# Transformer block mixing short convolution, sparse attention and retention, then feed-forward

A Trainium2 kernel in Tile, and a series of changes to it. Each change is traced through the code, then its result is given.

Weights stream through `Item` objects: `load` brings raw tiles in on the sync queue, `split` makes a high and a low float32r part on ScalarE and VectorE, and `consume` runs the matmuls, for most items the three-term ones of `mm3`. PSUM is shared as three `mm` banks and five `aux` banks. In the head, `head_square` squares the input, `head_rstd` sums the squares against `ones`, and `spread` turns the per-token factor `rs0` into `rstd` for all partitions. Attention and retention are generators that `stream` advances between weight items, and their gated outputs are summed before the `mix` projection and the feed-forward part. Tile derives the semaphores from the order in which the code reads and writes each tile, and a tag's slots are reused once the earlier tile's readers are done.

## The inputs

The reference program's inputs, by name, type and shape:

~~~text
x: float32 [1, 256, 1024]
attn_norm_w: float32 [1, 1024]
w_in: float32 [1, 1024, 11824]
ret_norm_w: float32 [1, 1024]
w_ret_out: float32 [1, 1024, 1024]
sc_conv_w: float32 [1, 3, 1024]
w_sc_out: float32 [1, 1024, 1024]
nsa_cmp_pos: float32 [1, 2, 32, 64]
nsa_cmp_w1: float32 [1, 2, 2048, 256]
nsa_cmp_w2: float32 [1, 2, 256, 64]
w_nsa_out: float32 [1, 1024, 1024]
w_mix_out: float32 [1, 1024, 1024]
ffn_norm_w: float32 [1, 1024]
w_ffn_up: float32 [1, 1024, 5632]
ffn_conv_w: float32 [1, 3, 5632]
w_ffn_down: float32 [1, 2816, 1024]
final_norm_w: float32 [1024]
~~~

## The kernel

This version passes the check below. Parts that the changes do not touch are left out, as marked.

~~~python
import math
from contextlib import ExitStack
import numpy as np
import concourse.bass as bass
import concourse.tile as tile
from concourse import mybir
from concourse._compat import with_exitstack
from concourse.masks import make_identity
F32 = mybir.dt.float32
F32R = mybir.dt.float32r
AF = mybir.ActivationFunctionType
OP = mybir.AluOpType
AX = mybir.AxisListType
PSUM = bass.MemoryType.PSUM
S = 256
D = 1024
KB = 8
NEG = -1e30
BIG = 3.0e38
EPS = 1e-6
NF = 22
RQ, RK, RV, RG = 0, 512, 1024, 2048
SB, SC, SX, NQ = 3072, 4096, 5120, 6144
KC, VC, KS, VS, KW, VW = 7168, 7424, 7680, 7936, 8192, 8448
NG, MG = 8704, 8752
CV_ATT, CV_RET, CV_FFN, CV_SC, CV_FC, CV_POS, CV_W2K, CV_W2V = 0, 8, 16, 24, 48, 180, 212, 468
CV_N = 596
CM_Z, CM_T, CM_C0, CM_C1, CM_ANY, CM_BLK, CM_SEL = 0, 128, 384, 400, 416, 418, 422
CM_N = 486
# ... lines 30 to 42 left out
_ORDER = _schedule()
_INDEX = {k: i for i, k in enumerate(_ORDER)}
@with_exitstack
def kernel_body(
# ... lines 47 to 51 left out
    wv: bass.AP,
    cv: bass.AP,
    fin: bass.AP,
    cm: bass.AP,
    rc: bass.AP,
    out: bass.AP,
):
    nc = tc.nc
    V, A, T, G = nc.vector, nc.scalar, nc.tensor, nc.gpsimd
    def f32(ap):
        return ap.bitcast(F32)
    def pool(name, **kw):
        return tc.tile_pool(name=name, bufs=1, reuse_waits="tile", **kw)
    keep = ctx.enter_context(pool("keep"))
    wpool = ctx.enter_context(pool("wpool"))
    psum = ctx.enter_context(tc.tile_pool(name="psum", bufs=1, space=PSUM))
    mix_es = ctx.enter_context(ExitStack())
    def bank(tag):
        t = psum.tile([128, 512], F32, tag=tag, name=f"ps_{tag}", bufs=3 if tag == "mm" else 5)
        return t
    ident = keep.tile([128, 128], F32, name="ident")
    cvt = keep.tile([128, CV_N], F32, name="cvt")
    cmt = keep.tile([128, CM_N], F32, name="cmt")
    mhalf = keep.tile([128, 2], F32, name="mhalf")
    rethalf = keep.tile([128, 8], F32, name="rethalf")
    RAWB, SPB = 4, 5
    def ring(p, nb):
        def get():
            return [p.tile([128, 1024], F32R, tag=n, name=n, bufs=nb) for n in ("whi", "wlo")]
        return [get] * nb
    splitters, count = ring(wpool, SPB), [0]
    class Item:
        def __init__(self, srcs, consume, pull=0):
            self.srcs, self.consume, self.pull = srcs, consume, pull
            self.raw, self.parts = [], []
        def load(self):
            for ap, n in self.srcs:
                r = wpool.tile([128, 1024], F32, tag="raw", name="raw", bufs=RAWB)
                nc.sync.dma_start(r[:, :n], ap)
                self.raw.append(r)
        def split(self):
            for (ap, n), r in zip(self.srcs, self.raw):
                hi, lo = splitters[count[0] % len(splitters)]()
                count[0] += 1
                A.copy(hi[:, :n], r[:, :n])
                V.tensor_sub(lo[:, :n], r[:, :n], f32(hi[:, :n]))
                self.parts.append((hi, lo))
    def halves(name, i):
        w = wp[_INDEX[(name, i)]]
        return [(w[:, 0:1024], 1024), (w[:, 1024:2048], 1024)]
    def then(it, f, before=False):
        old = it.consume
        def go(parts):
            if before:
                f()
            old(parts)
            if not before:
                f()
        it.consume = go
        return it
    def piece(name, i, consume, **kw):
        return Item(halves(name, i), consume, **kw)
    def mm(o, l, r, start, stop):
        T.matmul(o, l, r, start=start, stop=stop, skip_group_check=True)
    def mm3(o, l, r, start, stop):
        (lh, ll), (rh, rl) = l, r
        mm(o, lh, rh, start, False)
        mm(o, lh, rl, False, False)
        mm(o, ll, rh, False, stop)
    pending = []
    def later(f):
        pending.append(f)
    def stream(items, gen=None, la=2, ls=1):
        n = len(items)
        for i in range(-la, n):
            if 0 <= i + la < n and not items[i + la].raw:
                items[i + la].load()
            if 0 <= i + ls < n and not items[i + ls].parts:
                items[i + ls].split()
            if i < 0:
# ... lines 132 to 137 left out
            for _ in range(items[i].pull):
                if gen is not None:
                    next(gen, None)
    def f_consume(act, evac, kmajor=False):
        def go(parts):
            ah, al = act() if callable(act) else act
            ps = bank("mm")
            order = [(b, k) for k in range(KB) for b in range(2)] if kmajor else [(b, k) for b in range(2) for k in range(KB)]
            for n, (b, k) in enumerate(order):
                hi, lo = parts[b]
                c = slice(k * 128, (k + 1) * 128)
                o = ps[:, b * 256 : (b + 1) * 256]
                start = n == 0 if kmajor else k == 0
                mm3(o, (hi[:, c], lo[:, c]), (ah[:, k, :], al[:, k, :]), start, k == KB - 1)
            evac(ps)
        return go
    def t_pair(name, i0, act, evac, **kw):
        ah, al = act
        st = {}
        def go(half):
            def run(parts):
                for t in range(2):
                    if half == 0:
                        st[t] = bank("mm")
                    for q, (hi, lo) in enumerate(parts):
                        for kk in range(2):
                            k = half * 4 + q * 2 + kk
                            c = slice(kk * 512, (kk + 1) * 512)
                            a = slice(t * 128, (t + 1) * 128)
                            mm3(st[t], (ah[:, k, a], al[:, k, a]), (hi[:, c], lo[:, c]), k == 0, k == KB - 1)
                    if half == 1:
                        evac(t, st[t])
            return run
        return [piece(name, i0, go(0), **kw), piece(name, i0 + 1, go(1), **kw)]
    yp = mix_es.enter_context(pool("yp"))
    hT = [yp.tile([128, KB, S], F32R, tag=n, name=n) for n in ("hTh", "hTl")]
    M = []
    rstd = yp.tile([128, S], F32, name="rstd")
    ones = yp.tile([128, 128], F32, name="ones")
    xT_s = yp.tile([128, KB, S], F32, tag="ysch", name="xT_s")
    xw = [yp.tile([128, KB, S], F32R, tag=n, name=n) for n in ("ynsah", "ynsal")]
    sq = yp.tile([128, KB, S], F32, tag="yscl", name="sq")
    attn_w = yp.tile([128, KB], F32, name="attn_w")
    nc.scalar.dma_start(attn_w, cv[:, CV_ATT : CV_ATT + KB])
    V.memset(mhalf, -0.5)
    warm = yp.tile([128, 2], F32, name="warm")
    A.activation(warm, mhalf, AF.Exp)
    V.memset(ones, 1.0)
    make_identity(nc, ident)
    def attw(k):
        return attn_w[:, k : k + 1]
    def head_load(c):
        nc.sync.dma_start(xT_s[:, 2 * c : 2 * c + 2, :], xT[:, 2 * c : 2 * c + 2, :])
    def head_chunk(c):
        for k in range(2 * c, 2 * c + 2):
            A.activation(xw[0][:, k, :], xT_s[:, k, :], AF.Copy, scale=attw(k))
            V.scalar_tensor_tensor(
                xw[1][:, k, :], xT_s[:, k, :], attw(k), f32(xw[0][:, k, :]), op0=OP.mult, op1=OP.subtract
            )
    def head_square(c):
        cs = slice(2 * c, 2 * c + 2)
        A.activation(sq[:, cs, :], xT_s[:, cs, :], AF.Square)
    def row_rstd(ps, rs):
        V.tensor_scalar(rs, ps, 1.0 / D, EPS, op0=OP.mult, op1=OP.add)
        G.tensor_tensor(rs, rs, mhalf, op=OP.pow)
    def spread(rs, tmp, dst):
        pb = bank("aux")
        for t in range(2):
            c = slice(t * 128, (t + 1) * 128)
            V.tensor_scalar(tmp[:, c], ident, rs[:, t : t + 1], None, op0=OP.mult)
            mm(pb[:, c], ones, tmp[:, c], True, True)
        V.tensor_copy(dst, pb[:, 0:S])
    rs0 = yp.tile([128, 2], F32, name="rs0")
    def head_rstd():
        ps = bank("aux")
        for t in range(2):
            for k in range(KB):
                mm(ps[:, t : t + 1], sq[:, k, t * 128 : (t + 1) * 128], ones[:, 0:1], k == 0, k == KB - 1)
        row_rstd(ps[:, 0:2], rs0)
        spread(rs0, sq[:, 1, :], rstd)
    def head_h():
        for k in range(KB):
            V.scalar_tensor_tensor(xT_s[:, k, :], xT_s[:, k, :], attw(k), rstd, op0=OP.mult, op1=OP.mult)
            if k % 2 == 1:
                c = slice(k - 1, k + 1)
                A.copy(hT[0][:, c, :], xT_s[:, c, :])
                V.tensor_sub(hT[1][:, c, :], xT_s[:, c, :], f32(hT[0][:, c, :]))
    att_es = ExitStack()
    at = att_es.enter_context(pool("at"))
    kd = [at.tile([128, 4, 528], F32R, name=n) for n in ("kdh", "kdl")]
    vz = at.tile([128, 2, 2, 4, 128], F32R, name="vz")
    vbd = at.tile([128, 4, 4, 128], F32R, name="vbd")
    sg = at.tile([128, 2, 48], F32, name="sg")
    KCOL = {("ks", 1): 0, ("ks", 0): 128, ("kw", 0): 272, ("kw", 1): 400}
    sc_tmp = att_es.enter_context(pool("sc_tmp"))
    cp_es = ExitStack()
    cp = cp_es.enter_context(pool("cp"))
    splitters += [lambda: (lambda z: (z[:, 0, :], z[:, 1, :]))(yp.tile([128, 2, 1024], F32R, tag="m", name="w_m"))]
    blk = {}
    def cmp_raw_evac(kv):
        def evac(ps):
            p4 = ps.rearrange("p (b t) -> p b t", b=2)
            d = cp.tile([128, 4, S], F32, tag="dd", name="dd", bufs=2)
            dv = d.rearrange("p (b two) t -> p b two t", two=2)
            for par in range(2):
                r = slice(par * 64, par * 64 + 64)
                V.tensor_tensor(dv[0:64, :, par, :], p4[r], rstd[r].unsqueeze(1).to_broadcast([64, 2, S]), op=OP.mult)
            nc.scalar.dma_start(d[64:128, :, 0 : S - 1], d[0:64, :, 1:S])
            bb = cp.tile([128, 16, 2, 4, 16], F32R, tag="bb", name="bb", bufs=2)
            G.memset(f32(bb), 0.0)
            pos = cvt[:, CV_POS + 16 * kv : CV_POS + 16 * kv + 16]
            A.copy(bb[:, :, 0, 0, 15], pos)
            V.tensor_sub(bb[:, :, 1, 0, 15], pos, f32(bb[:, :, 0, 0, 15]))
            d5 = d.rearrange("p g (c l two) -> p l g c two", two=2, l=8)
            for i in range(2):
                src = d5[:, :, :, i : i + 15, 0]
                hi, lo = (bb[:, 8 * i : 8 * i + 8, x, :, 0:15] for x in range(2))
                A.copy(hi, src)
                V.tensor_sub(lo, src, f32(hi))
            blk[kv] = bb.rearrange("p l s g c -> p l (s g c)")
        return evac
    def key_evac(name):
        def evac(ps):
            p4 = ps.rearrange("p (b t) -> p b t", b=2)
            for par in range(2):
                r = slice(par * 64, par * 64 + 64)
                o = slice(64 - par * 64, 128 - par * 64)
                kv4 = [k.rearrange("p (b two) t -> p b two t", two=2) for k in kd]
                for t in range(2):
                    c = KCOL[(name, t)]
                    src = p4[r, :, t * 128 : (t + 1) * 128]
                    dst = [k[r, :, par, c : c + 128] for k in kv4]
                    A.copy(dst[0], src)
                    V.tensor_sub(dst[1], src, f32(dst[0]))
                c = min(KCOL[(name, t)] for t in range(2))
                for k in kv4:
                    nc.gpsimd.dma_start(k[o, :, par, c : c + 256], k[r, :, par, c : c + 256])
        return evac
    hid = {}
    def w1_consume(kv, half):
        def go(parts):
            if half == 0:
                hid[kv] = bank("aux")
            ps = hid[kv][:, 0:256]
            for q, (hi, lo) in enumerate(parts):
                for l in range(4):
                    lp = half * 8 + q * 4 + l
                    c = slice(l * 256, (l + 1) * 256)
                    mm(ps, blk[kv][:, lp, :], hi[:, c], lp == 0, False)
                    mm(ps, blk[kv][:, lp, :], lo[:, c], False, lp == 15)
            if half == 1:
                compress_act(kv, ps)
        return go
    def compress_act(kv, ps):
        zr = cp.tile([128, 256], F32, tag="zr", name="zr", bufs=1)
        A.copy(zr, ps)
        later(lambda: compress_gelu(kv, zr))
    def compress_gelu(kv, zr):
        a = math.sqrt(2.0 / math.pi)
        pz = bank("aux")
        z = pz[0:64, 0:256]
        mm(z, cmt[:, CM_SEL : CM_SEL + 64], zr, True, True)
        s1 = cp.tile([64, 256], F32, tag="s1", name="s1", bufs=2)
        A.activation(s1, z, AF.Square)
        V.tensor_scalar(s1, s1, 0.044715, 1.0, op0=OP.mult, op1=OP.add)
        V.tensor_mul(s1, s1, z)
        A.activation(s1, s1, AF.Tanh, scale=a)
        V.scalar_tensor_tensor(s1, s1, 1.0, z, op0=OP.add, op1=OP.mult)
        later(lambda: compress_out(kv, s1))
    def compress_out(kv, th):
# ... lines 308 to 310 left out
        ht = cp.tile([128, 2, 64], F32, tag="ht", name="ht", bufs=2)
# ... lines 312 to 314 left out
        else:
            hr = cp.tile([128, 2, 4, 8, 16], F32, tag="dd", name="hr", bufs=2)
# ... lines 317 to 320 left out
    def compress_k(ht):
        pk = bank("aux")
        for n in range(2):
            w = cvt[:, CV_W2K + 128 * n : CV_W2K + 128 * n + 128]
            mm(pk[:, 0:64], w, ht[:, n, :], n == 0, n == 1)
        pkv = pk[:, 0:64].rearrange("p (g c) -> p g c", g=4)
        A.copy(kd[0][:, :, 256:272], pkv)
        V.tensor_sub(kd[1][:, :, 256:272], pkv, f32(kd[0][:, :, 256:272]))
    def compress_v(hr):
# ... lines 330 to 334 left out
        vf = cp.tile([128, 4, 4, 64], F32, tag="dd", name="vf", bufs=2)
# ... lines 336 to 341 left out
    def vv_evac(t, br, ps):
        rs = rs0[:, t : t + 1]
        pv = ps[:, 0:256].rearrange("p (g d) -> p g d", g=4)
        hi, lo = vz[:, t, br, :, 0:64], vz[:, t, br, :, 64:128]
        A.activation(hi, pv, AF.Copy, scale=rs)
        V.scalar_tensor_tensor(lo, pv, rs, f32(hi), op0=OP.mult, op1=OP.subtract)
    def vv_items():
        st = {}
        def go(ks, off):
            def run(parts):
                if ks[0] == 0:
                    st["a"] = [bank("mm"), bank("mm")]
                    st["w"] = bank("mm")
                for k in ks:
                    hi, lo = parts[k - off]
                    for t in range(2):
                        a = slice(t * 128, (t + 1) * 128)
                        l = (xw[0][:, k, a], xw[1][:, k, a])
                        mm3(st["a"][t][:, 0:304], l, (hi[:, 0:304], lo[:, 0:304]), k == 0, k == 7)
                        mm3(
                            st["w"][:, t * 256 : t * 256 + 256],
                            l,
                            (hi[:, 304:560], lo[:, 304:560]),
                            k == 0 and t == 0,
                            k == 7,
                        )
                if ks[-1] == 7:
                    for t in range(2):
                        vv_evac(t, 0, st["a"][t])
                        A.activation(sg[:, t, :], st["a"][t][:, 256:304], AF.Tanh, scale=rsh[:, t : t + 1])
                        V.tensor_scalar(sg[:, t, :], sg[:, t, :], 1.0, 0.5, op0=OP.add, op1=OP.mult)
                    for t in range(2):
                        vv_evac(t, 1, st["w"][:, t * 256 : t * 256 + 256])
                    cg = sg[:, 0, :].rearrange("p (h b) -> p h b", b=3)[:, :, 0:1]
                    V.tensor_scalar(cg, cg, cmt[:, CM_ANY : CM_ANY + 1], None, op0=OP.mult)
            return run
# ... lines 378 to 384 left out
    def q_evac(g):
        def evac(ps):
            p4 = ps.rearrange("p (b t) -> p b t", b=2)
            qs = at.tile([128, 2, 2, S], F32R, tag="qs", name="qs", bufs=2)
            for par in range(2):
                r = slice(par * 64, par * 64 + 64)
                o = slice((1 - par) * 64, (1 - par) * 64 + 64)
                A.mul(qs[r, par], p4[r], 0.125)
                V.scalar_tensor_tensor(qs[o, par], p4[r], 0.125, f32(qs[r, par]), op0=OP.mult, op1=OP.subtract)
            qs_t[g] = qs
        return evac
    def soft_step(u, t, pr):
# ... lines 397 to 399 left out
        p = aw.tile([128, 528 if t else 272], F32, tag=f"P{t}", name=f"P{t}", bufs=4)
        st = aw.tile([128, 3], F32, tag="st", name="st", bufs=6)
        sm = aw.tile([128, 3], F32, tag="sm", name="sm", bufs=6)
        gv = sg.rearrange("p t (g a b r) -> p t g b a r", g=4, a=2, b=2)
        u["P"][(t, pr)] = p
        if t == 0:
            b0 = bank("aux")
            mm(b0[:, 0:272], lw, kd[0][:, g, 128:400], True, False)
            mm(b0[:, 0:272], lw, kd[1][:, g, 128:400], False, True)
            regs = [
                (0, b0[:, 128:144], 128, 16, CM_C0),
# ... lines 411 to 413 left out
        else:
            b0, b1 = bank("aux"), bank("aux")
            mm(b0[:, 0:272], lw, kd[0][:, g, 0:272], True, False)
            mm(b0[:, 0:272], lw, kd[1][:, g, 0:272], False, True)
            mm(b1[:, 0:256], lw, kd[0][:, g, 272:528], True, False)
            mm(b1[:, 0:256], lw, kd[1][:, g, 272:528], False, True)
            regs = [
                (0, b0[:, 256:272], 256, 16, CM_C1),
# ... lines 422 to 424 left out
        for r, src, c, n, mk in regs:
            V.tensor_tensor_reduce(
                p[:, c : c + n], src, cmt[:, mk : mk + n], -1.0, BIG, OP.add, OP.min, st[:, r : r + 1]
            )
        for r, src, c, n, mk in regs:
# ... lines 430 to 443 left out
    JOBS = [
        [(0, pr, t, (0 if t == 0 else 128), pr * 256 + t * 128) for pr in range(2) for t in range(2)],
        [(1, pr, t, (144 if t == 0 else 272), pr * 256 + t * 128) for pr in range(2) for t in range(2)],
        [(br, pr, 1, (0 if br == 0 else 400), br * 256 + pr * 128) for br in range(2) for pr in range(2)],
    ]
    def pt_step(u, j):
        pt = bank("aux")
        for br, pr, t, c, dst in JOBS[j]:
            T.transpose(pt[:, dst : dst + 128], u["P"][(t, pr)][:, c : c + 128], ident)
        ph = aw.tile([128, 512], F32R, tag="ph", name="ph", bufs=2)
        pl = aw.tile([128, 512], F32R, tag="pl", name="pl", bufs=2)
        A.copy(ph, pt)
        V.tensor_sub(pl, pt, f32(ph))
        u[j] = (ph, pl)
    def av_step(u, j):
        g = u["g"]
        ph, pl = u.pop(j)
        if j == 0:
            u["og"] = bank("aux")
        og = u["og"]
        if j < 2:
            mm(og, vz[:, 0, j, g, :], ph, j == 0, False)
            mm(og, vz[:, 0, j, g, :], pl, False, False)
        else:
            o = og.rearrange("p (b t) -> p b t", b=2)[:, :, 128:256]
            for br in range(2):
                c = slice(br * 256, br * 256 + 256)
                for x in (ph, pl):
                    mm(o, vz[:, 1, br, g, :], x[:, c].rearrange("p (b t) -> p b t", b=2), False, False)
    def pc_step(u):
        if u["pcT"] is None:
            return
        pt = bank("aux")
        for t in range(2):
            T.transpose(pt[:, t * 128 : (t + 1) * 128], u["pc"][:, t, :], ident)
        ch = u["pcT"]
        A.copy(ch, pt[:, 0:S])
        V.tensor_sub(ch[64:128], pt[64:128, 0:S], f32(ch[64:128]))
    def out_step(u):
        g, par, og = u["g"], u["par"], u["og"]
        og3 = og.rearrange("p (b t) -> p b t", b=2)
        for pr in range(2):
            mm(og3[:, pr, :], vbd[:, g, par + 2 * pr, :], u["pcT"], False, pr == 1)
        low = aw.tile([64, 2, S], F32, tag="low", name="low", bufs=1)
        A.copy(low, og3[64:128])
        V.tensor_add(u["y"][par * 64 : par * 64 + 64], og3[0:64], low)
        if par == 1:
            cs = slice(2 * g, 2 * g + 2)
            A.copy(ynsa[0][:, cs, :], u["y"])
            V.tensor_sub(ynsa[1][:, cs, :], u["y"], f32(ynsa[0][:, cs, :]))
    def attention():
        units = []
        for g in range(4):
            for par in range(2):
                units.append({"g": g, "par": par, "P": {}})
        cur = {}
        for i in range(len(units) + 1):
            u = units[i] if i < len(units) else None
            v = units[i - 1] if i else None
            if u is not None:
                if u["par"] == 0:
                    cur["pc"] = aw.tile([128, 2, 128], F32, tag="pc", name="pc", bufs=2)
                    V.memset(cur["pc"], 0.0)
                    cur["y"] = aw.tile([128, 2, S], F32, tag="y", name="y", bufs=2)
                u["y"] = cur["y"]
                u["pc"] = cur["pc"]
            for k in range(4):
                if u is not None:
                    soft_step(u, k // 2, k % 2)
                if v is not None:
                    if k < 3:
                        pt_step(v, k)
                    if k == 0:
                        v["pcT"] = aw.tile([128, S], F32R, tag="ch", name="ch", bufs=2)
                        pc_step(v)
                    if k:
                        av_step(v, k - 1)
                    if k == 3:
                        out_step(v)
                yield
    def conv3(z, w, o, first_on_act=True):
        A.activation(o, z, AF.Copy, scale=w[2])
        V.scalar_tensor_tensor(o[:, 1:S], z[:, 0 : S - 1], w[1], o[:, 1:S], op0=OP.mult, op1=OP.add)
        V.scalar_tensor_tensor(o[:, 2:S], z[:, 0 : S - 2], w[0], o[:, 2:S], op0=OP.mult, op1=OP.add)
    def scx_evac(j):
        def evac(ps):
            sx = sc_tmp.tile([128, S], F32, tag="sx", name="sx", bufs=1)
            A.copy(sx, ps[:, S : 2 * S])
            V.tensor_mul(sx, ps[:, 0:S], sx)
            u = sc_tmp.tile([128, S], F32, tag="u", name="u", bufs=3)
            conv3(sx, [cvt[:, CV_SC + 8 * i + j : CV_SC + 8 * i + j + 1] for i in range(3)], u)
            sc_prod[j] = u
        return evac
    def sb_evac(i):
        def evac(ps):
            for b in range(2):
                j = 2 * i + b
                u = sc_prod[j]
                V.tensor_mul(u, ps[:, b * S : (b + 1) * S], u)
                A.copy(ysc[0][:, j, :], u)
                V.tensor_sub(ysc[1][:, j, :], u, f32(ysc[0][:, j, :]))
        return evac
    rsh = at.tile([128, 2], F32, name="rsh")
    def scx(j, **kw):
        return piece("scx", j, f_consume(hT, scx_evac(j)), **kw)
    def sbp(j, **kw):
        return piece("sb", j, f_consume(hT, sb_evac(j)), **kw)
    def nqp(g, **kw):
        return piece("nq", g, f_consume(hT, q_evac(g)), **kw)
    def head_rest():
        head_rstd()
        V.tensor_scalar(rsh, rs0, 0.5, None, op0=OP.mult)
    vv = vv_items()
    items = vv + [
        piece("kc", 0, f_consume(xw, cmp_raw_evac(0))),
        then(piece("vc", 0, f_consume(xw, cmp_raw_evac(1))), head_h, before=True),
        piece("ks", 0, f_consume(hT, key_evac("ks"))),
        piece("w1", 0, w1_consume(0, 0)),
        piece("kw", 0, f_consume(hT, key_evac("kw"))),
        piece("w1", 1, w1_consume(0, 1)),
        nqp(0),
        piece("w1", 2, w1_consume(1, 0)),
        scx(0),
        piece("w1", 3, w1_consume(1, 1)),
        scx(1),
    ]
    then(vv[1], head_rest)
    head_load(0)
    vv[0].load()
    head_load(1)
    vv[1].load()
    head_load(2)
    head_load(3)
    nc.sync.dma_start(cvt, cv)
    nc.sync.dma_start(cmt, cm)
    head_chunk(0)
    vv[0].split()
    head_chunk(1)
    vv[1].split()
    for c in range(2, 4):
        head_chunk(c)
    for c in range(4):
        head_square(c)
    V.tensor_scalar(rethalf, cvt[:, CV_RET : CV_RET + 8], 0.5, None, op0=OP.mult)
    stream(items)
    ynsa = [yp.tile([128, KB, S], F32R, tag=n, name=n) for n in ("ynsah", "ynsal")]
    ysc = [yp.tile([128, KB, S], F32R, tag=n, name=n) for n in ("ysch", "yscl")]
    stream([sbp(0), scx(2)])
    assert not pending
    splitters.pop()
    cp_es.close()
    aw = aw_es.enter_context(pool("aw"))
    thg = {}
    def mg_evac(key):
        def evac(ps):
            th = yp.tile([128, 512], F32, tag="thg", name="thg", bufs=6)
            A.activation(th, ps, AF.Tanh, scale=0.5)
            thg[key] = th
        return evac
    def o_evac(key):
        n, j = key
        def evac(ps):
            th = thg[key]
            if not M:
                M.append(yp.tile([128, KB, S], F32, tag="m", name="m"))
            d = M[0][:, 2 * j : 2 * j + 2, :].rearrange("p b t -> p (b t)")
            if n == "o_sc":
                V.scalar_tensor_tensor(d, th, 1.0, ps, op0=OP.add, op1=OP.mult)
                return
            V.scalar_tensor_tensor(th, th, 1.0, ps, op0=OP.add, op1=OP.mult)
            V.tensor_add(d, d, th)
            if n == "o_ret":
                hi, lo = (z[:, 2 * j : 2 * j + 2, :].rearrange("p b t -> p (b t)") for z in mT)
                A.mul(hi, d, 0.5)
                V.scalar_tensor_tensor(lo, d, 0.5, f32(hi), op0=OP.mult, op1=OP.subtract)
        return evac
    GATE = {"o_ret": 0, "o_sc": 1, "o_nsa": 2}
    YY = {"o_sc": ysc, "o_nsa": ynsa}
    def mgp(n, j, **kw):
        return piece("mg", GATE[n] * 4 + j, f_consume(hT, mg_evac((n, j))), **kw)
    def op(n, j, **kw):
        return piece(n, j, f_consume(YY[n], o_evac((n, j))), **kw)
    att = attention()
    items = []
    plan = [("q", 1, 2), ("x", 3, 2), ("b", 1, 1), ("x", 4, 2), ("x", 5, 1), ("q", 2, 2)]
    plan += [("b", 2, 1), ("x", 6, 2), ("x", 7, 1), ("q", 3, 2), ("b", 3, 1)]
    for kind, i, p in plan:
        items.append({"x": scx, "b": sbp, "q": nqp}[kind](i, pull=p))
    for j in range(4):
        items += [mgp("o_sc", j, pull=2), op("o_sc", j, pull=1)]
    for j in range(4):
        items += [mgp("o_nsa", j, pull=2)]
# ... lines 636 to 642 left out
    yret = [bp.tile([128, KB, S], F32R, tag=n, name=n) for n in ("yreth", "yretl")]
# ... lines 644 to 646 left out
    rct = rp.tile([128, 1536], F32, name="rct")
    nc.scalar.dma_start(rct, rc)
    qk = {n: [rp.tile([128, 4, S], F32R, name=f"{n}{x}") for x in "hl"] for n in ("q", "k")}
    rv = [rp.tile([128, 2, D], F32R, name=f"rv{x}") for x in "hl"]
    gg = {(t, c): rp.tile([128, 512], F32, name=f"gg{t}{c}") for t in range(2) for c in range(2)}
    def rope_evac(n, i):
        def evac(ps):
            p3 = ps.rearrange("p (h t) -> p h t", h=2)
            C = rct[:, 0:S].unsqueeze(1)
            Sn = rct[:, S : 2 * S].unsqueeze(1)
            t1 = rp.tile([128, 2, S], F32, tag="t1", name="t1", bufs=2)
            t2 = rp.tile([128, 2, S], F32, tag="t2", name="t2", bufs=1)
            V.tensor_tensor(t1, p3, C.to_broadcast([128, 2, S]), op=OP.mult)
            for a in range(2):
                o, r = slice(64 * a, 64 * a + 64), slice(64 - 64 * a, 128 - 64 * a)
                V.tensor_tensor(t2[o], p3[r], Sn[o].to_broadcast([64, 2, S]), op=OP.mult)
            V.tensor_add(t1, t1, t2)
            hi, lo = (z[:, 2 * i : 2 * i + 2, :] for z in qk[n])
            A.copy(hi, t1)
            V.tensor_sub(lo, t1, f32(hi))
        return evac
    def rv_evac(c):
        def evac(t, ps):
            hi, lo = (z[:, t, c * 512 : (c + 1) * 512] for z in rv)
            A.copy(hi, ps)
            V.tensor_sub(lo, ps, f32(hi))
        return evac
    def rg_evac(c):
        def evac(t, ps):
            g = gg[(t, c)]
            A.activation(g, ps, AF.Tanh, scale=0.5)
            V.scalar_tensor_tensor(g, g, 1.0, ps, op0=OP.add, op1=OP.mult)
        return evac
    def ret_scores(u):
        h = u["h"]
        (qh, ql), (kh, kl) = [[z[:, h, :] for z in qk[n]] for n in ("q", "k")]
        ps = bank("aux")
        for kt in range(2):
            ks = slice(kt * 128, (kt + 1) * 128)
# ... lines 686 to 688 left out
        s = rp.tile([128, 384], F32, tag="s", name="s", bufs=1)
        sh = rp.tile([128, 384], F32R, tag="sh", name="sh", bufs=2)
        sl = rp.tile([128, 384], F32R, tag="sl", name="sl", bufs=2)
# ... lines 692 to 697 left out
    def ret_values(u):
# ... lines 699 to 707 left out
        bs = rp.tile([128, 2, 6], F32, tag="bs", name="bs", bufs=2)
        mv = rp.tile([128, 2, 2], F32, tag="mv", name="mv", bufs=2)
        rs = rp.tile([128, 2], F32, tag="rs2", name="rs2", bufs=2)
# ... lines 711 to 721 left out
    def ret_out(u):
        h = u["h"]
        pt = bank("aux")
        for t in range(2):
            gt = gg[(t, h // 2)][:, (h % 2) * 256 : (h % 2) * 256 + 256]
# ... lines 727 to 734 left out
    def retention():
        us = [{"h": h} for h in range(4)]
        for i in range(6):
            if i < 4:
                ret_scores(us[i])
            if 1 <= i < 5:
                ret_values(us[i - 1])
            if i >= 2:
                ret_out(us[i - 2])
            yield
# ... lines 745 to 753 left out
    stream(items, ret)
    for _ in ret:
        pass
    r_es.close()
    mp = b_es.enter_context(pool("mp"))
    wpool2 = b_es.enter_context(pool("wpool2"))
    splitters += ring(wpool2, 3)
    mT = [yp.tile([128, KB, S], F32R, tag=n, name="mT") for n in ("ysch", "yscl")]
    x2T = mp.tile([128, KB, S], F32, name="x2T")
    nc.scalar.dma_start(x2T, xT)
    x2w = [yp.tile([128, KB, S], F32R, tag=n, name="x2w") for n in ("ynsah", "ynsal")]
    ps_q = []
    sq2 = []
    def half_stat(t, c):
        cc = slice(c * 512, c * 512 + 512)
        q = mp.tile([128, 2], F32, tag=f"ssq{c}", name="ssq", bufs=2)
        A.activation(hn[t][:, cc], x2[t][:, cc], AF.Square, accum_out=q[:, 0:1])
        if c == 0:
            V.tensor_scalar(q[:, 1:2], q[:, 0:1], 1.0 / D, EPS, op0=OP.mult, op1=OP.add)
            ssq[t] = q
        else:
            V.scalar_tensor_tensor(q[:, 1:2], q[:, 0:1], 1.0 / D, ssq[t][:, 1:2], op0=OP.mult, op1=OP.add)
            rs = mp.tile([128, 1], F32, tag="rs", name="rs", bufs=2)
            G.tensor_tensor(rs, q[:, 1:2], mhalf[:, 0:1], op=OP.pow)
            ssq[t] = rs
    ssq = {}
    def ffw(k):
        return cvt[:, CV_FFN + k : CV_FFN + k + 1]
    def mix_evac(j):
        def evac(ps):
            if j == 0:
                ps_q.append(bank("aux"))
                sq2.append(yp.tile([128, KB, S], F32, tag="m", name="sq2"))
            for k in (2 * j, 2 * j + 1):
                c = slice((k % 2) * S, (k % 2) * S + S)
                V.tensor_add(x2T[:, k, :], ps[:, c], x2T[:, k, :])
                A.activation(x2w[0][:, k, :], x2T[:, k, :], AF.Copy, scale=ffw(k))
                V.scalar_tensor_tensor(x2w[1][:, k, :], x2T[:, k, :], ffw(k), f32(x2w[0][:, k, :]), op0=OP.mult, op1=OP.subtract)
            ks = slice(2 * j, 2 * j + 2)
            A.activation(sq2[0][:, ks, :], x2T[:, ks, :], AF.Square)
            V.tensor_add(sq2[0][:, 2 * j, :], sq2[0][:, 2 * j, :], sq2[0][:, 2 * j + 1, :])
            if j:
                V.tensor_add(sq2[0][:, 0, :], sq2[0][:, 0, :], sq2[0][:, 2 * j, :])
        return evac
    def mix_sums():
        for t in range(2):
            mm(ps_q[0][:, t : t + 1], sq2[0][:, 0, t * 128 : (t + 1) * 128], ones[:, 0:1], True, True)
        row_rstd(ps_q[0][:, 0:2], rs0)
        spread(rs0, sq2[0][:, 1, :], rstd)
    items = []
    for j in range(4):
        items += [mgp("o_ret", j), op("o_ret", j)]
    items += [piece("mix", j, f_consume(mT, mix_evac(j), kmajor=j == 0)) for j in range(4)]
    fp = b_es.enter_context(pool("fp"))
    h2 = []
    finb = fp.tile([128, D], F32, name="finb")
    nc.scalar.dma_start(finb, fin.to_broadcast([128, D]))
    x2, hn = [], []
    NX = 4
    def ffn_h():
        h2.extend(yp.tile([128, KB, S], F32R, tag=n, name="h2") for n in ("hTh", "hTl"))
        for c in range(4):
            hf = fp.tile([128, 2, S], F32, tag="hf", name="hf", bufs=1)
            ks = slice(2 * c, 2 * c + 2)
            for b in range(2):
                k = 2 * c + b
                V.scalar_tensor_tensor(hf[:, b, :], x2T[:, k, :], ffw(k), rstd, op0=OP.mult, op1=OP.mult)
            A.copy(h2[0][:, ks, :], hf)
            V.tensor_sub(h2[1][:, ks, :], hf, f32(h2[0][:, ks, :]))
    def token_major():
        x2b = bp.tile([128, 2, D], F32, tag="yreth", name="x2b")
        hnb = bp.tile([128, 2, D], F32, tag="yretl", name="hnb")
        x2.extend(x2b[:, t, :] for t in range(2))
        hn.extend(hnb[:, t, :] for t in range(2))
        for t in range(2):
            for c in range(2):
                pt = bank("mm")
                for b in range(4):
                    T.transpose(pt[:, b * 128 : (b + 1) * 128], x2T[:, 4 * c + b, t * 128 : (t + 1) * 128], ident)
                A.copy(x2[t][:, c * 512 : (c + 1) * 512], pt)
    acts = {}
    def up_evac(j):
        def evac(ps):
            if j == 0:
                mix_sums()
            if j % 2 == 0:
                acts[j // 2] = [fp.tile([128, 2, S], F32R, tag=f"act{x}", name=f"act{x}", bufs=3) for x in "hl"]
            u = fp.tile([128, 2, S], F32, tag="uu", name="uu", bufs=3)
            if j < NX:
                z = fp.tile([128, 2, S], F32, tag="zz", name="zz", bufs=1)
                zf = z.rearrange("p b t -> p (b t)")
                V.tensor_tensor(z, ps.rearrange("p (b t) -> p b t", b=2), rstd.unsqueeze(1).to_broadcast([128, 2, S]), op=OP.mult)
                ps = zf
            for b in range(2):
                ch = j + NF * b
                conv3(
                    ps[:, b * S : (b + 1) * S],
                    [cvt[:, CV_FC + 44 * i + ch : CV_FC + 44 * i + ch + 1] for i in range(3)],
                    u[:, b, :],
                )
            A.activation(u[:, 0, :], u[:, 0, :], AF.Silu)
            V.tensor_mul(u[:, 0, :], u[:, 0, :], u[:, 1, :])
            hi, lo = (z[:, j % 2, :] for z in acts[j // 2])
            A.copy(hi, u[:, 0, :])
            V.tensor_sub(lo, u[:, 0, :], f32(hi))
        return evac
    pd = {}
    def dn_consume(i):
        def go(parts):
            ah, al = acts[i]
            last = i == NF // 2 - 1
            for t in range(2):
                a = slice(t * 128, (t + 1) * 128)
                for c in range(2):
                    if i == 0:
                        pd[(t, c)] = bank("aux")
                    w = slice(c * 512, (c + 1) * 512)
                    for kk, (hi, lo) in enumerate(parts):
                        mm3(
                            pd[(t, c)],
                            (ah[:, kk, a], al[:, kk, a]),
                            (hi[:, w], lo[:, w]),
                            i == 0 and kk == 0,
                            last and kk == 1,
                        )
                    if last:
                        V.tensor_add(x2[t][:, w], pd[(t, c)], x2[t][:, w])
                        half_stat(t, c)
                        V.tensor_mul(x2[t][:, w], x2[t][:, w], finb[:, w])
            if last:
                for t in range(2):
                    finish(t)
        return go
    def finish(t):
        rs = ssq[t]
        c0, c1 = slice(0, 512), slice(512, 1024)
        A.activation(hn[t][:, c0], x2[t][:, c0], AF.Copy, scale=rs)
        nc.sync.dma_start(out[:, t, c0], hn[t][:, c0])
        V.tensor_scalar(hn[t][:, c1], x2[t][:, c1], rs, None, op0=OP.mult)
        nc.scalar.dma_start(out[:, t, c1], hn[t][:, c1])
    for j in range(NF):
        act = x2w if j < NX else lambda: h2
        it = piece("up", j, f_consume(act, up_evac(j), kmajor=j == 0))
        if j == NX - 1:
            then(it, ffn_h, before=True)
        if j == NF - 4:
            then(it, token_major)
        items.append(it)
        if j % 2 == 1 and j >= 3:
            items.append(piece("dn", j // 2 - 1, dn_consume(j // 2 - 1)))
    items.append(piece("dn", NF // 2 - 1, dn_consume(NF // 2 - 1)))
    stream(items)
    b_es.close()
def _consts():
    p = np.arange(128)
    cm = np.zeros((128, CM_N), np.float32)
    cm[:, CM_T : CM_T + 128] = np.where(p[None, :] <= p[:, None], 0.0, NEG)
    c = np.arange(16)
    for t, o in ((0, CM_C0), (1, CM_C1)):
        tok = p[:, None] + 128 * t
        cm[:, o : o + 16] = np.where((16 * c[None, :] + 31 <= tok) & (c[None, :] < 15), 0.0, NEG)
    cm[:, CM_ANY] = p >= 31
    h = (p // 16) % 4
    for q in range(4):
        cm[:, CM_BLK + q] = h == q
    j = np.arange(64)
    cm[:, CM_SEL : CM_SEL + 64] = (p[:, None] % 64 == j[None, :]) * 1.0 + (p[:, None] % 64 == 15) * 1.0
    rc = np.zeros((128, 1536), np.float32)
    theta = 10000.0 ** (-np.linspace(0.0, 1.0, 64, dtype=np.float32))
    pos = np.arange(S).astype(np.float32)
    ang = (pos[None, :] * np.tile(theta, 2).astype(np.float32)[:, None]).astype(np.float32)
    rc[:, 0:S] = np.cos(ang)
    rc[:, S : 2 * S] = np.where(p[:, None] < 64, -1.0, 1.0) * np.sin(ang)
    for hh in range(4):
        lg = np.log1p(-(2.0 ** (-5.0 - hh)))
        rel = np.arange(256)[None, :] - p[:, None]
        rc[:, 512 + 256 * hh : 512 + 256 * (hh + 1)] = np.where(rel >= 0, np.exp(lg * np.maximum(rel, 0)), 0.0) * 128.0**-0.5
    return cm, rc
def _pack(w):
    w_in = w["w_in"][0]
    def fm(src, *cols):
        b = np.stack([src[:, c : c + 128].reshape(KB, 128, 128) for c in cols])
        return b.transpose(2, 0, 1, 3).reshape(128, 2048)
    def tm(src, col, half):
        return src[half * 512 : half * 512 + 512, col : col + 512].reshape(4, 128, 512).transpose(1, 0, 2).reshape(128, 2048)
# ... lines 939 to 943 left out
    up, dn = w["w_ffn_up"][0], w["w_ffn_down"][0]
    wp = np.empty((len(_ORDER), 128, 2048), np.float32)
    for n, (name, i) in enumerate(_ORDER):
        if name in single:
# ... lines 948 to 965 left out
    def pk(v):
        return v.reshape(-1, 128).T
# ... lines 968 to 989 left out
def kernel(**inputs):
# ... lines 991 to 996 left out
    for name, a in _pack({k: np.asarray(v) for k, v in inputs.items()}).items():
        a = np.ascontiguousarray(a)
        arrays[f"in_{name}_dram"] = a
        args.append(nc.dram_tensor(f"in_{name}_dram", a.shape, _mybir.dt.from_np(a.dtype), kind="ExternalInput").ap())
    args.append(nc.dram_tensor("out_0_dram", (128, 2, D), F32, kind="ExternalOutput").ap())
# ... lines 1002 to 1007 left out
~~~

## The check

Each version is built for the chip and then run in the instruction-level simulator with its race detector on. The run must end, and the outputs must be finite and agree with the reference within bounds. A version can fail by a data race (a PSUM bank conflict among them), a semaphore race, a deadlock, NaN or inf, wrong values, a read of memory that it has not written, or a refusal by the build. The simulator fills memory that was never written with NaN and refuses most reads of bytes that still belong to an earlier tile. Tile gives a tile its slot at its first write; tiles of one tag take their slots in the order in which the code first writes them, while other ready work may be reordered; a deadlock over slots is found when the kernel is built.

## Change 1, to the kernel above

This one passes the check and is taken as given; some later changes start from it.

~~~diff
--- before.py
+++ after.py
@@ -75,6 +75,7 @@
     mhalf = keep.tile([128, 2], F32, name="mhalf")
     rethalf = keep.tile([128, 8], F32, name="rethalf")
     RAWB, SPB = 4, 5
+    WARM = 8
     def ring(p, nb):
         def get():
             return [p.tile([128, 1024], F32R, tag=n, name=n, bufs=nb) for n in ("whi", "wlo")]
@@ -112,7 +113,7 @@
     def piece(name, i, consume, **kw):
         return Item(halves(name, i), consume, **kw)
     def mm(o, l, r, start, stop):
-        T.matmul(o, l, r, start=start, stop=stop, skip_group_check=True)
+        return T.matmul(o, l, r, start=start, stop=stop, skip_group_check=True)
     def mm3(o, l, r, start, stop):
         (lh, ll), (rh, rl) = l, r
         mm(o, lh, rh, start, False)
@@ -179,6 +180,7 @@
     sq = yp.tile([128, KB, S], F32, tag="yscl", name="sq")
     attn_w = yp.tile([128, KB], F32, name="attn_w")
     nc.scalar.dma_start(attn_w, cv[:, CV_ATT : CV_ATT + KB])
+    V.memset(ones, 1.0)
     V.memset(mhalf, -0.5)
     warm = yp.tile([128, 2], F32, name="warm")
     A.activation(warm, mhalf, AF.Exp)
@@ -197,6 +199,9 @@
     def head_square(c):
         cs = slice(2 * c, 2 * c + 2)
         A.activation(sq[:, cs, :], xT_s[:, cs, :], AF.Square)
+        V.tensor_add(sq[:, 2 * c, :], sq[:, 2 * c, :], sq[:, 2 * c + 1, :])
+        if c:
+            V.tensor_add(sq[:, 0, :], sq[:, 0, :], sq[:, 2 * c, :])
     def row_rstd(ps, rs):
         V.tensor_scalar(rs, ps, 1.0 / D, EPS, op0=OP.mult, op1=OP.add)
         G.tensor_tensor(rs, rs, mhalf, op=OP.pow)
@@ -211,8 +216,7 @@
     def head_rstd():
         ps = bank("aux")
         for t in range(2):
-            for k in range(KB):
-                mm(ps[:, t : t + 1], sq[:, k, t * 128 : (t + 1) * 128], ones[:, 0:1], k == 0, k == KB - 1)
+            mm(ps[:, t : t + 1], sq[:, 0, t * 128 : (t + 1) * 128], ones[:, 0:1], True, True)
         row_rstd(ps[:, 0:2], rs0)
         spread(rs0, sq[:, 1, :], rstd)
     def head_h():
@@ -567,15 +571,16 @@
         piece("w1", 3, w1_consume(1, 1)),
         scx(1),
     ]
-    then(vv[1], head_rest)
+    then(vv[2], head_rest)
     head_load(0)
     vv[0].load()
     head_load(1)
     vv[1].load()
     head_load(2)
     head_load(3)
-    nc.sync.dma_start(cvt, cv)
-    nc.sync.dma_start(cmt, cm)
+    vv[2].load()
+    nc.scalar.dma_start(cvt, cv)
+    nc.scalar.dma_start(cmt, cm)
     head_chunk(0)
     vv[0].split()
     head_chunk(1)
~~~

## Change 2, on top of change 1

~~~diff
--- before.py
+++ after.py
@@ -180,7 +180,6 @@
     sq = yp.tile([128, KB, S], F32, tag="yscl", name="sq")
     attn_w = yp.tile([128, KB], F32, name="attn_w")
     nc.scalar.dma_start(attn_w, cv[:, CV_ATT : CV_ATT + KB])
-    V.memset(ones, 1.0)
     V.memset(mhalf, -0.5)
     warm = yp.tile([128, 2], F32, name="warm")
     A.activation(warm, mhalf, AF.Exp)
@@ -199,9 +198,6 @@
     def head_square(c):
         cs = slice(2 * c, 2 * c + 2)
         A.activation(sq[:, cs, :], xT_s[:, cs, :], AF.Square)
-        V.tensor_add(sq[:, 2 * c, :], sq[:, 2 * c, :], sq[:, 2 * c + 1, :])
-        if c:
-            V.tensor_add(sq[:, 0, :], sq[:, 0, :], sq[:, 2 * c, :])
     def row_rstd(ps, rs):
         V.tensor_scalar(rs, ps, 1.0 / D, EPS, op0=OP.mult, op1=OP.add)
         G.tensor_tensor(rs, rs, mhalf, op=OP.pow)
@@ -571,7 +567,7 @@
         piece("w1", 3, w1_consume(1, 1)),
         scx(1),
     ]
-    then(vv[2], head_rest)
+    then(vv[1], head_rest)
     head_load(0)
     vv[0].load()
     head_load(1)
~~~

The change removes the earlier memset of `ones` and the vector adds in `head_square`, and attaches `head_rest` to `vv[1]` instead of `vv[2]`. Two things are to be checked: whether the remaining memset of `ones` comes before every matmul that reads it, and whether the rows of `sq` that `head_rstd` multiplies by `ones` together carry the squares of all `KB` chunks.

After the diff one `V.memset(ones, 1.0)` is left, the line below `A.activation(warm, mhalf, AF.Exp)`. The matmuls with `ones` as an operand stand in `head_rstd`, `spread` and `mix_sums`. The first of them is reached through `head_rest`, attached to `vv[1]` and called within `stream(items)`; `mix_sums` is called from `up_evac`. All follow the memset in code order, so Tile makes them wait for it, and this place holds.

`head_square(c)` now only writes `sq[:, cs, :]`, so each of the 8 rows holds the squares of its own chunk and row 0 those of chunk 0. `head_rstd` still issues one matmul per `t`, on `sq[:, 0, t * 128 : (t + 1) * 128]` with both flags `True`. A matmul is `lhsT.T @ rhs` (the Trainium skill, "TensorE: Matmul & The Clock Gate"), so it sums row 0 over 128 partitions: 128 of 1024 squares.

`row_rstd` still scales by `1.0 / D` with `D = 1024`. With chunks of equal energy the mean square is 8 times too small and `rs0` about 2.8 times too large; `rstd` and `rsh` inherit that, and the activations that the head normalises are scaled wrongly.

Verdict: it gives wrong values.

Result: the version gave wrong values.

~~~text
output 0 (1, 256, 1024): relative error 1.104e+00 (under 2e-2 is asked for); farthest at (0, 9, 730): 19.7038631439209 for -25.197429656982422
~~~

## Change 3, to the kernel above

~~~diff
--- before.py
+++ after.py
@@ -75,6 +75,7 @@
     mhalf = keep.tile([128, 2], F32, name="mhalf")
     rethalf = keep.tile([128, 8], F32, name="rethalf")
     RAWB, SPB = 4, 5
+    WARM = 8
     def ring(p, nb):
         def get():
             return [p.tile([128, 1024], F32R, tag=n, name=n, bufs=nb) for n in ("whi", "wlo")]
@@ -182,6 +183,9 @@
     V.memset(mhalf, -0.5)
     warm = yp.tile([128, 2], F32, name="warm")
     A.activation(warm, mhalf, AF.Exp)
+    pw = bank("aux")
+    for _ in range(WARM):
+        mm(pw[:, 0:128], ones, ones, True, True)
     V.memset(ones, 1.0)
     make_identity(nc, ident)
     def attw(k):
@@ -567,15 +571,16 @@
         piece("w1", 3, w1_consume(1, 1)),
         scx(1),
     ]
-    then(vv[1], head_rest)
+    then(vv[2], head_rest)
     head_load(0)
     vv[0].load()
     head_load(1)
     vv[1].load()
     head_load(2)
     head_load(3)
-    nc.sync.dma_start(cvt, cv)
-    nc.sync.dma_start(cmt, cm)
+    vv[2].load()
+    nc.scalar.dma_start(cvt, cv)
+    nc.scalar.dma_start(cmt, cm)
     head_chunk(0)
     vv[0].split()
     head_chunk(1)
~~~

The change adds `WARM` matmuls on `ones` into a PSUM bank `pw`, moves `head_rest` to `vv[2]`, loads `vv[2]` before the first split, and issues the `cvt` and `cmt` loads from the scalar queue. Two things are to be checked: whether the early `vv[2]` load can obtain its `raw` slots without a deadlock, and whether `ones` has been written when the `pw` matmuls read it.

The tag `raw` has `RAWB = 4` slots, handed out in the order `vv[0].load()`, `vv[1].load()`, `vv[2].load()`. A slot returns when the `A.copy` and `V.tensor_sub` of that item's `split` have read it. `vv[0].split()` needs only its own raw tiles, which come first in that order, and `whi`/`wlo` slots that nothing has used yet. The loads `head_load(0)` to `head_load(3)` stand ahead of `vv[2].load()`, and `cvt` and `cmt` have left the sync queue. A waiting `vv[2]` load therefore holds up nothing that frees its slot, and no circle closes.

`ones = yp.tile([128, 128], F32, name="ones")` only declares the tile. Its one write is `V.memset(ones, 1.0)`, which stands below the new loop. The loop issues 8 times `mm(pw[:, 0:128], ones, ones, True, True)`, with `ones` as both operands. Tile takes dependencies from code order: the matmuls find no earlier writer to wait for, and the memset becomes a write after their reads.

The first of these matmuls reads `ones` while its bytes are unwritten. This breaks the check's rule against a read of memory that the version has not written.

Verdict: it reads memory that it has not written, or goes out of bounds.

Result: the version read memory that it had not written, or went out of bounds.

~~~text
RuntimeError: Attempt to read data for sbuf tensor ones_75 (id: 14) accessed memory that's uninitialized
~~~

## Change 4, on top of change 1

~~~diff
--- before.py
+++ after.py
@@ -113,7 +113,7 @@
     def piece(name, i, consume, **kw):
         return Item(halves(name, i), consume, **kw)
     def mm(o, l, r, start, stop):
-        return T.matmul(o, l, r, start=start, stop=stop, skip_group_check=True)
+        T.matmul(o, l, r, start=start, stop=stop, skip_group_check=True)
     def mm3(o, l, r, start, stop):
         (lh, ll), (rh, rl) = l, r
         mm(o, lh, rh, start, False)
@@ -184,7 +184,9 @@
     V.memset(mhalf, -0.5)
     warm = yp.tile([128, 2], F32, name="warm")
     A.activation(warm, mhalf, AF.Exp)
-    V.memset(ones, 1.0)
+    pw = bank("aux")
+    for _ in range(WARM):
+        mm(pw[:, 0:128], ones, ones, True, True)
     make_identity(nc, ident)
     def attw(k):
         return attn_w[:, k : k + 1]
@@ -216,7 +218,8 @@
     def head_rstd():
         ps = bank("aux")
         for t in range(2):
-            mm(ps[:, t : t + 1], sq[:, 0, t * 128 : (t + 1) * 128], ones[:, 0:1], True, True)
+            for k in range(KB):
+                mm(ps[:, t : t + 1], sq[:, k, t * 128 : (t + 1) * 128], ones[:, 0:1], k == 0, k == KB - 1)
         row_rstd(ps[:, 0:2], rs0)
         spread(rs0, sq[:, 1, :], rstd)
     def head_h():
@@ -571,7 +574,7 @@
         piece("w1", 3, w1_consume(1, 1)),
         scx(1),
     ]
-    then(vv[2], head_rest)
+    then(vv[1], head_rest)
     head_load(0)
     vv[0].load()
     head_load(1)
~~~

The change replaces the later memset of `ones` with `WARM` matmuls into `pw`, makes `head_rstd` accumulate over all `KB` rows of `sq`, returns `head_rest` to `vv[1]`, and drops the return value of `mm`. Two things are to be checked: whether `ones` is written before the `pw` matmuls read it, and whether the rows of `sq` that `head_rstd` sums count each square exactly once.

The version it starts from writes `ones` twice; the diff keeps the `V.memset(ones, 1.0)` just below the `attn_w` DMA. The 8 matmuls into `pw[:, 0:128]` follow it in code order, so Tile makes them wait for VectorE. `pw` takes one of the 5 `aux` banks, and `mm3` discards what `mm` returns. This place holds.

`head_square` keeps its folds. Write s0 to s7 for the squares of the 8 chunks. After c = 0 to 3, row 0 of `sq` holds s0+…+s7, rows 2, 4 and 6 hold s2+s3, s4+s5 and s6+s7, and the odd rows 1, 3, 5 and 7 still hold s1, s3, s5 and s7.

`head_rstd` now accumulates all rows, from `k == 0` to `k == KB - 1`. Row 0 alone is already complete; the other seven add again. The totals are s0 once, s1, s2, s4 and s6 twice, s3, s5 and s7 three times: 18 terms where 8 belong. `row_rstd` divides by `D = 1024` all the same, so with equal chunks the mean square is 2.25 times too large and `rs0` and `rstd` are 1.5 times too small, which scales the normalised activations wrongly.

Verdict: it gives wrong values.

Result: the version gave wrong values.

~~~text
output 0 (1, 256, 1024): relative error 3.783e-01 (under 2e-2 is asked for); farthest at (0, 18, 737): 2.1767382621765137 for -13.135467529296875
~~~
